# A change to a kernel

A Trainium2 kernel in Tile. Each change is traced through the code before it is run; then its result is given, and at the end why.

## The inputs

From the reference program:

~~~python
D_MODEL = 2048
BATCH = 1
SEQ = 256
DEPTH = 1
CHUNK = 64
HEAD_DIM = 128
MIX_WIDTH = D_MODEL
N_HEADS_FOX = MIX_WIDTH // (2 * HEAD_DIM)
N_HEADS_SB = MIX_WIDTH // (2 * HEAD_DIM)
WIDTH_FOX = N_HEADS_FOX * HEAD_DIM
WIDTH_SB = N_HEADS_SB * HEAD_DIM
IN_COLS = 3 * WIDTH_FOX + N_HEADS_FOX + 3 * WIDTH_SB
D_FF = ((8 * D_MODEL // 3 + 255) // 256) * 256
CONV_WIDTH = 3
Q_BLOCK = 128
EPS = 1e-6
kernel_name = "fox_stickbreak_hybrid_convffn"
_drawn_inputs = setup_inputs
def setup_inputs(seed: int = 0) -> dict:
    key = jax.random.key(seed)
    ks = jax.random.split(key, 14)
    nrm = jax.random.normal
    f32 = jnp.float32
    return {
        "x": nrm(ks[0], (BATCH, SEQ, D_MODEL), f32),
        "attn_norm": 1.0 + 0.02 * nrm(ks[1], (DEPTH, D_MODEL), f32),
        "w_in": nrm(ks[2], (DEPTH, D_MODEL, IN_COLS), f32) * D_MODEL ** -0.5,
        "b_forget": 3.0 + 0.5 * nrm(ks[3], (DEPTH, N_HEADS_FOX), f32),
        "q_norm": 1.0 + 0.02 * nrm(ks[4], (DEPTH, HEAD_DIM), f32),
        "k_norm": 1.0 + 0.02 * nrm(ks[5], (DEPTH, HEAD_DIM), f32),
        "out_norm_fox": 1.0 + 0.02 * nrm(ks[6], (DEPTH, WIDTH_FOX), f32),
        "out_norm_sb": 1.0 + 0.02 * nrm(ks[7], (DEPTH, WIDTH_SB), f32),
        "w_out": nrm(ks[8], (DEPTH, MIX_WIDTH, D_MODEL), f32) * MIX_WIDTH ** -0.5,
        "ffn_norm": 1.0 + 0.02 * nrm(ks[9], (DEPTH, D_MODEL), f32),
        "w_up": nrm(ks[10], (DEPTH, D_MODEL, 2 * D_FF), f32) * D_MODEL ** -0.5,
        "conv_w": nrm(ks[11], (DEPTH, CONV_WIDTH, 2 * D_FF), f32) * CONV_WIDTH ** -0.5,
        "conv_b": 0.02 * nrm(ks[12], (DEPTH, 2 * D_FF), f32),
        "w_down": nrm(ks[13], (DEPTH, D_FF, D_MODEL), f32) * D_FF ** -0.5,
    }
def setup_inputs(seed=0):
    import zlib
    import numpy as np
    out = dict(_drawn_inputs(seed))
    spreads = {}
    factors = {'q_norm': 6.291,
     'k_norm': 5.396,
     'out_norm_fox': 5.074,
     'out_norm_sb': 5.313,
     'ffn_norm': 4.844,
     'conv_b': 5.169}
    for name, (base, spread) in spreads.items():
        noise = np.random.default_rng([zlib.crc32(name.encode()), seed]).standard_normal(out[name].shape)
        drawn = base * np.exp(spread * noise) if base else spread * noise
        out[name] = __import__('jax').numpy.asarray(drawn.astype(out[name].dtype))
    for name, factor in factors.items():
        out[name] = (out[name] * factor).astype(out[name].dtype)
    return out
~~~

## The kernel

This version passes the check below.

~~~python
from collections import deque
from contextlib import ExitStack, nullcontext
import concourse.bass as bass
import concourse.tile as tile
from concourse import mybir
from concourse._compat import with_exitstack
F32 = mybir.dt.float32
F32R = mybir.dt.float32r
AF = mybir.ActivationFunctionType
ALU = mybir.AluOpType
AX = mybir.AxisListType
P = 128
D = 2048
S = 256
NT = S // P
KT = D // P
HD = 128
NH = 8
WF = NH * HD
IN_COLS = 6 * WF + NH
DFF = 5632
NFT = DFF // P
EPS = 1e-6
BIG = -1.0e30
QSCALE = HD ** -0.5
C_ID, C_TRI, C_ONE = (P * i for i in range(3))
C_ROW = 3 * P
R_A, R_B, R_C, R_01, R_2, R_3, R_H = 0, 1, 2, 3, 4, 5, 6
C_MF = C_ROW + R_H + NH
C_MS, C_NTRI, C_NONE = (C_MF + P * i for i in range(1, 4))
C_COLS = C_MF + 4 * P
AHEAD = 200
WINDOW = 2
FFN_PARTS = [(max(f, 0), f + 8) for f in range(-4, NFT - 4, 8)]
@with_exitstack
def hybrid_layer(
    ctx: ExitStack,
    tc: tile.TileContext,
    x: bass.AP,
    attn_norm: bass.AP,
    w_in: bass.AP,
    b_forget: bass.AP,
    q_norm: bass.AP,
    k_norm: bass.AP,
    out_norm_fox: bass.AP,
    out_norm_sb: bass.AP,
    w_out: bass.AP,
    ffn_norm: bass.AP,
    w_up: bass.AP,
    conv_w: bass.AP,
    conv_b: bass.AP,
    w_down: bass.AP,
    cst: bass.AP,
    out: bass.AP,
):
    nc = tc.nc
    act, dve = nc.scalar, nc.vector
    act.preload_act_table_set("natural_log_exp_and_others")
    xf = x.rearrange("b s d -> (b s) d")
    of = out.rearrange("b s d -> (b s) d")
    wi, wo, wu, wd = w_in[0], w_out[0], w_up[0], w_down[0]
    const = ctx.enter_context(tc.tile_pool(name="const", bufs=1))
    big = ctx.enter_context(tc.tile_pool(name="big", bufs=1))
    small = ctx.enter_context(tc.tile_pool(name="small", bufs=4))
    psa = ctx.enter_context(tc.tile_pool(name="psa", bufs=2, space=bass.MemoryType.PSUM))
    psb = ctx.enter_context(tc.tile_pool(name="psb", bufs=2, space=bass.MemoryType.PSUM))
    def f32(t):
        return t.bitcast(F32)
    NC2 = 2 * NFT
    cs = const.tile([P, C_MF], F32, name="cs")
    prow = const.tile([50, P], F32, name="prow")
    bf = const.tile([P, NH], F32, name="bf")
    x2 = big.tile([P, NT, D], F32, name="x2")
    xt = [x2[:, t, :] for t in range(NT)]
    xp = xf.rearrange("(t p) d -> p t d", p=P)
    def load_x(k, n):
        nc.sync.dma_start(x2[:, :, k * P : (k + n) * P], xp[:, :, k * P : (k + n) * P])
    with tc.high_priority(offset=AHEAD):
        load_x(0, 2)
        nc.sync.dma_start(cs[:, :P], cst[:, :P])
        nc.sync.dma_start(prow[:KT, :], attn_norm[0].rearrange("(n p) -> n p", p=P))
    ident = cs[:, C_ID : C_ID + P]
    tri = cs[:, C_TRI : C_TRI + P]
    tri_one = cs[:, C_TRI : C_TRI + 2 * P]
    ones = cs[:, C_ONE : C_ONE + P]
    def row(i):
        return cs[:, C_ROW + i : C_ROW + i + 1]
    def load_parameters(masks):
        r0 = KT
        for src, n in (
            (ffn_norm, KT), (out_norm_fox, NH), (out_norm_sb, NH), (q_norm, 1), (k_norm, 1)
        ):
            nc.sync.dma_start(prow[r0 : r0 + n, :], src[0].rearrange("(n p) -> n p", p=P))
            r0 += n
        nc.sync.dma_start(cs[:, P:], cst[:, P:C_MF])
        nc.sync.dma_start(masks, cst[:, C_MF:])
        nc.sync.dma_start(bf, b_forget.to_broadcast([P, NH]))
    def rsqrt(out_, ss, scale, n):
        a = small.tile([P, n], F32, name="rs_a", tag=f"rs_a{n}")
        y = small.tile([P, n], F32, name="rs_y", tag=f"rs_y{n}")
        u = small.tile([P, n], F32, name="rs_u", tag=f"rs_u{n}")
        dve.tensor_scalar(a, ss, scale, EPS, op0=ALU.mult, op1=ALU.add)
        act.activation(y, a, AF.Ln)
        act.activation(y, y, AF.Exp, scale=-0.5)
        dve.tensor_tensor(u, a, y, op=ALU.mult)
        dve.tensor_tensor(u, u, y, op=ALU.mult)
        dve.tensor_scalar(u, u, -0.5, 1.5, op0=ALU.mult, op1=ALU.add)
        dve.tensor_tensor(out_, y, u, op=ALU.mult)
    pcol = const.tile([P, 50], F32, name="pcol")
    ga = const.tile([P, KT], F32, name="ga")
    g_ffn = pcol[:, KT : 2 * KT]
    g_fox, g_sb = pcol[:, 2 * KT : 2 * KT + NH], pcol[:, 2 * KT + NH : 2 * KT + 2 * NH]
    g_q, g_k = pcol[:, 48:49], pcol[:, 49:50]
    def columns(dst, rows, n):
        pp = psb.tile([P, 512], F32, name="pp", tag="t")
        nc.tensor.transpose(pp[:, :n], rows, ident[:n, :n])
        dve.tensor_copy(dst, pp[:, :n])
    hT = big.tile([P, KT, 2, S], F32R, name="hT")
    def transposed_split(k, g):
        ps = psb.tile([P, 2, S], F32, name="ps_x", tag="t")
        for j in range(2):
            for t in range(NT):
                nc.tensor.transpose(
                    ps[:, j, t * P : (t + 1) * P], xt[t][:, (k + j) * P : (k + j + 1) * P], ident
                )
        for j in range(2):
            i = k + j
            act.activation(hT[:, i, 0, :], ps[:, j, :], AF.Identity, scale=g[:, i : i + 1])
            dve.scalar_tensor_tensor(
                hT[:, i, 1, :], ps[:, j, :], g[:, i : i + 1], f32(hT[:, i, 0, :]),
                op0=ALU.mult, op1=ALU.subtract,
            )
    def sums_of_squares(ss, c):
        for t in range(NT):
            junk = late.tile([P, 512], F32, name="junk", tag="raw", bufs=4)
            act.activation(junk, xt[t][:, c * 512 : (c + 1) * 512], AF.Square, accum_out=ss[:, t, c : c + 1])
    def token_factors(ss, n):
        rstd = const.tile([P, NT], F32, name=f"rstd{n}")
        ssum = small.tile([P, NT], F32, name="ssum", tag="ssum")
        dve.tensor_reduce(ssum, ss, axis=AX.X, op=ALU.add)
        rsqrt(rstd, ssum, 1.0 / D, NT)
        dg = []
        for t in range(NT):
            dg.append(small.tile([P, P], F32, name="dg", tag="dg", bufs=2))
            dve.tensor_scalar(dg[t], ident, rstd[:, t : t + 1], None, op0=ALU.mult)
        return rstd, dg
    def in_every_partition(dg, n, pool):
        R = pool.tile([P, S], F32, name=f"R{n}")
        pr = psb.tile([P, S], F32, name="pr", tag="t")
        for t in range(NT):
            nc.tensor.matmul(pr[:, t * P : (t + 1) * P], ones, dg[t], start=t == 0, stop=t == NT - 1)
        dve.tensor_copy(R, pr)
        return R
    waiting = deque()
    def step():
        for g in list(waiting)[:WINDOW]:
            if next(g, g) is g:
                waiting.remove(g)
    def finish():
        while waiting:
            step()
    def load(src, into=None):
        raw = into if into is not None else wraw.tile([P, 2048], F32, name="w_raw", tag="w_raw")
        a, b = src.shape[1:]
        nc.sync.dma_start(raw[:, : a * b].rearrange("p (a b) -> p a b", a=a), src)
        return raw
    def split(raw, a, b):
        hi = whi.tile([P, 2048], F32R, name="w_hi", tag="w_hi")
        lo = wlo.tile([P, 2048], F32R, name="w_lo", tag="w_lo")
        n = a * b
        act.copy(hi[:, :n], raw[:, :n])
        dve.tensor_tensor(lo[:, :n], raw[:, :n], f32(hi[:, :n]), op=ALU.subtract)
        return (
            hi[:, :n].rearrange("p (a b) -> p a b", a=a),
            lo[:, :n].rearrange("p (a b) -> p a b", a=a),
        )
    def weights(src, a, b):
        with tc.high_priority(offset=AHEAD):
            return split(load(src), a, b)
    def rows_of(w, k0, n, c0, cols):
        return w[k0 * P : (k0 + n) * P, c0 : c0 + cols].rearrange("(k p) c -> p k c", p=P)
    def in_three(accs, parts, n, lhs, starts, stops):
        hi, lo = parts
        order = [(i, l, hi) for i in range(n) for l in range(2)] + [(i, 0, lo) for i in range(n)]
        for j, (i, l, r) in enumerate(order):
            for t, o in enumerate(accs):
                nc.tensor.matmul(
                    o, lhs(i, l, t), r[:, i, :], start=starts and j == 0,
                    stop=stops and j == 3 * n - 1, skip_group_check=len(accs) == 1 and not starts,
                )
    def of_half(h, part, t):
        return h[:, part, t * P : (t + 1) * P]
    def token_major(lhs, w, k0, nk, c0, cols, pieces=None, before=None):
        acc = psa.tile([P, NT, 512], F32, name="acc", tag="acc")
        k = 0
        for n in pieces or [4] * (nk // 4):
            if before:
                before(k, n)
            parts = weights(rows_of(w, k0 + k, n, c0, cols), n, cols)
            in_three(
                [acc[:, t, :cols] for t in range(NT)], parts, n,
                lambda i, part, t: of_half(lhs(k + i), part, t), k == 0, k + n == nk,
            )
            k += n
            step()
        return acc
    def from_features(acc, parts, kh, n=8):
        hi, lo = parts
        for i0 in range(0, 8, n):
            for i in range(i0, i0 + n):
                k = 8 * kh + i
                for j in range(2):
                    nc.tensor.matmul(
                        acc[:, j, :], hi[:, i, j * P : (j + 1) * P],
                        hT[:, k].rearrange("p a b -> p (a b)"), start=k == 0, stop=False,
                    )
            for i in range(i0, i0 + n):
                k = 8 * kh + i
                for j in range(2):
                    nc.tensor.matmul(
                        acc[:, j, S:], lo[:, i, j * P : (j + 1) * P], hT[:, k, 0, :],
                        start=False, stop=k == KT - 1,
                    )
    def feature_major(w, c0, pool, tag):
        acc = pool.tile([P, 2, 512], F32, name="pu", tag=tag)
        for kh in range(2):
            from_features(acc, weights(rows_of(w, 8 * kh, 8, c0, 2 * P), 8, 2 * P), kh)
            step()
        return acc
    def summed(pool, acc, tag, **kw):
        t2 = pool.tile([P, 2, S], F32, name="t2", tag=tag, **kw)
        with tc.high_priority(offset=2 * AHEAD):
            act.copy(t2, acc[:, :, S:])
            dve.tensor_tensor(t2, acc[:, :, :S], t2, op=ALU.add)
        return t2
    with ExitStack() as actx:
        at = actx.enter_context(tc.tile_pool(name="at", bufs=1))
        pss = actx.enter_context(tc.tile_pool(name="pss", bufs=2, space=bass.MemoryType.PSUM))
        tmp = actx.enter_context(tc.tile_pool(name="tmp", bufs=2))
        wraw = actx.enter_context(tc.tile_pool(name="wraw", bufs=3))
        whi = actx.enter_context(tc.tile_pool(name="whi", bufs=2))
        wlo = actx.enter_context(tc.tile_pool(name="wlo", bufs=2))
        late = actx.enter_context(tc.tile_pool(name="late", bufs=1))
        def project(c0, cols, **kw):
            return token_major(lambda k: hT[:, k], wi, 0, KT, c0, cols, **kw)
        def scaled(dst, ps, t):
            act.activation(dst, ps, AF.Identity, scale=rstd1[:, t : t + 1])
        def to_heads(dst, rows, t, scale):
            ps = psb.tile([P, 4, P], F32, name="ps_h", tag="t")
            for h in range(4):
                nc.tensor.transpose(ps[:, h, :], rows[:, h * HD : (h + 1) * HD], ident)
            act.activation(dst[:, :, t * P : (t + 1) * P], ps, AF.Identity, scale=scale)
        def fox_rows(acc, dst, g):
            rows = []
            for t in range(NT):
                raw = late.tile([P, 512], F32, name="raw", tag="raw", bufs=4)
                scaled(raw, acc[:, t, :], t)
                rows.append(raw)
            for t in range(NT):
                raw = rows[t]
                r3 = raw.rearrange("p (h d) -> p h d", h=4)
                sq = late.tile([P, 512], F32, name="sq", tag="raw", bufs=4)
                dve.tensor_tensor(sq, raw, raw, op=ALU.mult)
                ss = small.tile([P, 4], F32, name="ss", tag="ss")
                dve.tensor_reduce(ss, sq.rearrange("p (h d) -> p h d", h=4), axis=AX.X, op=ALU.add)
                r = small.tile([P, 4], F32, name="r", tag="r")
                rsqrt(r, ss, 1.0 / HD, 4)
                dve.tensor_tensor(r3, r3, r.unsqueeze(2).to_broadcast([P, 4, HD]), op=ALU.mult)
            yield
            yield
            for t in range(NT):
                to_heads(dst, rows[t], t, g)
                yield
        oT = [late.tile([P, 2, S], F32R, name=f"oT{h}") for h in range(2 * NH - 4)]
        oT += [hT[:, KT - 4 + i] for i in range(4)]
        ssq = [late.tile([P, S], F32, name=f"ssq{i}") for i in range(2)]
        def attended(po, h, g, group):
            o = oT[group * NH + h]
            act.activation(o[:, 0, :], po, AF.Identity, scale=g[:, h : h + 1])
            dve.scalar_tensor_tensor(
                o[:, 1, :], po, g[:, h : h + 1], f32(o[:, 0, :]), op0=ALU.mult, op1=ALU.subtract
            )
            if h == 0:
                act.activation(ssq[group], po, AF.Square)
            else:
                sq = tmp.tile([P, S], F32, name="osq", tag="t1", bufs=3)
                act.activation(sq, po, AF.Square)
                dve.tensor_tensor(ssq[group], ssq[group], sq, op=ALU.add)
        def opening(k, n):
            if k % 4 and k > 2:
                return
            n = 2 if k < 4 else 4
            with tc.high_priority(offset=AHEAD):
                if k == 0:
                    columns(ga, prow[:KT, :], KT)
                else:
                    load_x(k, n)
                for j in range(k, k + n, 2):
                    transposed_split(j, ga)
        acc_q0 = project(0, 512, pieces=(2,) * 8, before=opening)
        masks = late.tile([P, 4 * P], F32, name="masks", tag="raw", bufs=4)
        load_parameters(masks)
        ss1 = const.tile([P, NT, 4], F32, name="ss1")
        for c in range(4):
            sums_of_squares(ss1, c)
        rstd1, dg1 = token_factors(ss1, 1)
        columns(pcol, prow, 50)
        identR = at.tile([P, P], F32R, name="identR")
        masksR = at.tile([P, 4 * P], F32R, name="masksR")
        dve.tensor_copy(identR, ident)
        dve.tensor_copy(masksR, masks)
        maskS, ntri = masksR[:, P : 2 * P], masksR[:, 2 * P :]
        mask2 = f32(masksR[:, :P]).unsqueeze(1).to_broadcast([P, 2, P])
        gq = const.tile([P, 1], F32, name="gq")
        dve.tensor_scalar(gq, g_q, QSCALE, None, op0=ALU.mult)
        def heads_tile(name):
            return at.tile([P, 4, S], F32, name=name, tag="qk", bufs=4)
        qT0 = heads_tile("qA0")
        waiting.append(fox_rows(acc_q0, qT0, gq))
        step()
        vA = at.tile([P, NT, WF], F32, name="vA")
        lf = at.tile([P, 2, NT, NH], F32, name="lf")[:, 0]
        for j in range(3):
            acc = project(2 * WF + 344 * j, 344)
            n = 344 if j < 2 else 336
            for t in range(NT):
                scaled(vA[:, t, 344 * j : 344 * j + n], acc[:, t, :n], t)
                if j == 2:
                    dve.scalar_tensor_tensor(
                        lf[:, t, :], acc[:, t, 336:344], rstd1[:, t : t + 1], bf,
                        op0=ALU.mult, op1=ALU.add,
                    )
        chi = at.tile([P, S], F32R, name="chi")
        cL = at.tile([P, S], F32R, name="cL")
        cR = at.tile([P, S], F32, name="cR")
        def gates():
            la = tmp.tile([P, NT, NH], F32, name="la", tag="la")
            act.activation(la, lf, AF.Abs)
            act.activation(la, la, AF.Exp, scale=-1.0)
            act.activation(la, la, AF.Ln, bias=1.0)
            dve.scalar_tensor_tensor(lf, lf, 0.0, la, op0=ALU.min, op1=ALU.subtract)
            lrep = tmp.tile([P, NT, 16, NH], F32, name="lrep", tag="t1", bufs=3)
            for t in range(NT):
                dve.tensor_copy(lrep[:, t], lf[:, t, :].unsqueeze(1).to_broadcast([P, 16, NH]))
            yield
            pc = psb.tile([P, 512], F32, name="pc", tag="t")
            l0 = lrep[:, 0].rearrange("p a b -> p (a b)")
            l1 = lrep[:, 1].rearrange("p a b -> p (a b)")
            nc.tensor.matmul(pc[:, :S], l0, tri_one, start=True, stop=False)
            nc.tensor.matmul(pc[:, P:S], l1, tri, start=False, stop=True)
            clo = tmp.tile([P, S], F32, name="clo", tag="t1", bufs=3)
            act.copy(chi, pc[:, :S])
            dve.tensor_tensor(clo, pc[:, :S], f32(chi), op=ALU.subtract)
            ct = tmp.tile([P, S], F32, name="ct", tag="t1", bufs=3)
            dve.tensor_scalar(ct, clo, row(R_B), row(R_C), op0=ALU.mult, op1=ALU.add)
            dve.scalar_tensor_tensor(cL, f32(chi), row(R_A), ct, op0=ALU.mult, op1=ALU.add)
            ct2 = tmp.tile([P, S], F32, name="ct2", tag="t1", bufs=3)
            dve.tensor_scalar(ct2, clo, row(R_3), row(R_01), op0=ALU.mult, op1=ALU.add)
            dve.scalar_tensor_tensor(cR, f32(chi), row(R_2), ct2, op0=ALU.mult, op1=ALU.add)
        waiting.append(gates())
        step()
        def fox_head(h, qT, kT, first):
            while any(g in waiting for g in first):
                yield
            cRh = tmp.tile([P, S], F32R, name="cRh", tag="cRh")
            dve.tensor_scalar(cRh, cR, row(R_H + h), None, op0=ALU.mult)
            yield
            ps = pss.tile([P, 3, P], F32, name="ps_s", tag="s")
            q, k = qT[:, h % 4, :], kT[:, h % 4, :]
            s0, s1 = ps[:, 0, :], ps[:, 1:3, :].rearrange("p a b -> p (a b)")
            nc.tensor.matmul(s0, q[:, :P], k[:, :P], start=True, stop=False)
            nc.tensor.matmul(s1, q[:, P:], k, start=False, stop=False)
            nc.tensor.matmul(s0, cL[:, :P], cRh[:, :P], start=False, stop=False)
            nc.tensor.matmul(s1, cL[:, P:], cRh, start=False, stop=True)
            diagonal = ps[:, 0::2, :]
            dve.tensor_tensor(diagonal, diagonal, mask2, op=ALU.add)
            nm = small.tile([P, NT], F32, name="nm", tag="nm")
            dve.tensor_reduce(nm[:, 0:1], s0, axis=AX.X, op=ALU.max, negate=True)
            dve.tensor_reduce(nm[:, 1:2], s1, axis=AX.X, op=ALU.max, negate=True)
            l = small.tile([P, NT], F32, name="l", tag="l")
            pr = tmp.tile([P, 3, P], F32, name="pr", tag="pr")
            p0, p1 = pr[:, 0, :], pr[:, 1:3, :].rearrange("p a b -> p (a b)")
            act.activation(p0, s0, AF.Exp, bias=nm[:, 0:1], accum_out=l[:, 0:1])
            act.activation(p1, s1, AF.Exp, bias=nm[:, 1:2], accum_out=l[:, 1:2])
            rl = small.tile([P, NT], F32, name="rl", tag="rl")
            dve.reciprocal(rl, l)
            dve.tensor_scalar(p0, p0, rl[:, 0:1], None, op0=ALU.mult)
            dve.tensor_scalar(p1, p1, rl[:, 1:2], None, op0=ALU.mult)
            yield
            yield
            pt = pss.tile([P, 3, P], F32, name="ps_p", tag="s")
            for i in range(3):
                nc.tensor.transpose(pt[:, i, :], pr[:, i, :], ident)
            pT = tmp.tile([P, 3, P], F32, name="pT", tag="pT")
            act.copy(pT, pt)
            yield
            po = psb.tile([P, S], F32, name="ps_o", tag="t")
            hs = slice(h * HD, (h + 1) * HD)
            nc.tensor.matmul(po, vA[:, 0, hs], pT[:, 0:2, :].rearrange("p a b -> p (a b)"), start=True, stop=False)
            nc.tensor.matmul(po[:, P:], vA[:, 1, hs], pT[:, 2, :], start=False, stop=True)
            attended(po, h, g_fox, 0)
        for half in range(2):
            if half:
                qT = heads_tile("qA1")
                waiting.append(fox_rows(project(512, 512), qT, gq))
                step()
            else:
                qT = qT0
            kT = heads_tile(f"kA{half}")
            waiting.append(fox_rows(project(WF + 512 * half, 512), kT, g_k))
            step()
            first = list(waiting)
            for h in range(4 * half, 4 * half + 4):
                waiting.append(fox_head(h, qT, kT, first))
        B0 = 3 * WF + NH
        R1 = in_every_partition(dg1, 1, at)
        R1q = at.tile([P, S], F32, name="R1q")
        dve.tensor_scalar(R1q, R1, QSCALE, None, op0=ALU.mult)
        def sb_heads(c0, scale, name):
            dst = heads_tile(name)
            for i in range(0, 4, 2):
                acc = feature_major(wi, c0 + i * P, psa, "acc")
                t2 = summed(tmp, acc, "t2", bufs=1)
                dve.tensor_tensor(
                    dst[:, i : i + 2, :], t2, scale.unsqueeze(1).to_broadcast([P, 2, S]), op=ALU.mult
                )
            return dst
        def sb_head(h, qT, kT, v):
            q, k = qT[:, h % 4, :], kT[:, h % 4, :]
            ps = pss.tile([P, 3, P], F32, name="ps_z", tag="s")
            z0, z1 = ps[:, 0:2, :].rearrange("p a b -> p (a b)"), ps[:, 2, :]
            zz = ps.rearrange("p a b -> p (a b)")
            mm = nc.tensor.matmul
            mm(z0, k[:, :P], q, start=True, stop=False)
            mm(z1, k[:, P:], q[:, P:], start=False, stop=False)
            mm(ps[:, 0, :], identR, maskS, start=False, stop=False)
            mm(z1, identR, maskS, start=False, stop=True)
            e = tmp.tile([P, 3 * P], F32, name="e", tag="pr")
            act.activation(e, zz, AF.Abs)
            act.activation(e, e, AF.Exp, scale=-1.0)
            act.activation(e, e, AF.Ln, bias=1.0)
            sp = tmp.tile([P, 3 * P], F32, name="sp", tag="sp", bufs=1)
            dve.scalar_tensor_tensor(sp, zz, 0.0, e, op0=ALU.max, op1=ALU.add)
            sps = tmp.tile([P, 2, 3 * P], F32R, name="sps", tag="sps")
            act.copy(sps[:, 0, :], sp)
            dve.tensor_tensor(sps[:, 1, :], sp, f32(sps[:, 0, :]), op=ALU.subtract)
            yield
            for i in range(2):
                s = sps[:, i, :]
                mm(z0, ntri[:, :P], s[:, : 2 * P], start=False, stop=False, skip_group_check=True)
                mm(ps[:, 1, :], ntri[:, P:], s[:, 2 * P :], start=False, stop=False, skip_group_check=True)
                mm(z1, ntri[:, :P], s[:, 2 * P :], start=False, stop=i == 1, skip_group_check=True)
            w = tmp.tile([P, 3, P], F32, name="w", tag="pT")
            act.activation(w, ps, AF.Exp)
            yield
            po = psb.tile([P, S], F32, name="ps_o", tag="t")
            hs = slice((h % 4) * HD, (h % 4 + 1) * HD)
            mm(po, v[:, 0, hs], w[:, 0:2, :].rearrange("p a b -> p (a b)"), start=True, stop=False)
            mm(po[:, P:], v[:, 1, hs], w[:, 2, :], start=False, stop=True)
            attended(po, h, g_sb, 1)
        for half in range(2):
            qT = sb_heads(B0 + 512 * half, R1q, f"qB{half}")
            kT = sb_heads(B0 + WF + 512 * half, R1, f"kB{half}")
            v = at.tile([P, NT, 512], F32, name=f"vB{half}", tag="vB", bufs=1)
            acc = project(B0 + 2 * WF + 512 * half, 512)
            for t in range(NT):
                scaled(v[:, t, :], acc[:, t, :], t)
            for h in range(4 * half, 4 * half + 4):
                waiting.append(sb_head(h, qT, kT, v))
        ss2 = const.tile([P, NT, 4], F32, name="ss2")
        def next_rows(c):
            for k in range(4 * c, 4 * c + 4, 2):
                transposed_split(k, g_ffn)
            yield
        for group in range(2):
            rg = const.tile([P, NT], F32, name=f"rg{group}")
            if group == 1:
                finish()
            for c in range(4):
                acc = token_major(lambda k: oT[group * NH + k], wo, group * NH, NH, 512 * c, 512)
                if c == 0:
                    pg = psb.tile([P, NT], F32, name="pg", tag="t")
                    for t in range(NT):
                        nc.tensor.matmul(
                            pg[:, t : t + 1], ssq[group][:, t * P : (t + 1) * P], ones[:, 0:1],
                            start=t == 0, stop=t == NT - 1,
                        )
                    rsqrt(rg, pg, 1.0 / WF, NT)
                for t in range(NT):
                    xs = xt[t][:, c * 512 : (c + 1) * 512]
                    dve.scalar_tensor_tensor(
                        xs, acc[:, t, :], rg[:, t : t + 1], xs, op0=ALU.mult, op1=ALU.add
                    )
                if group == 1:
                    sums_of_squares(ss2, c)
                    waiting.append(next_rows(c))
    rstd2, dg2 = token_factors(ss2, 2)
    ccol = const.tile([P, 4, NC2], F32, name="ccol")
    wlo = ctx.enter_context(tc.tile_pool(name="wlo2", bufs=3))
    whi = ctx.enter_context(tc.tile_pool(name="whi2", bufs=3))
    wraw = ctx.enter_context(tc.tile_pool(name="wraw2", bufs=4))
    wsum = ctx.enter_context(tc.tile_pool(name="wsum", bufs=1))
    ff = ctx.enter_context(tc.tile_pool(name="ff", bufs=2))
    fu = ctx.enter_context(tc.tile_pool(name="fu", bufs=1))
    psf = ctx.enter_context(tc.tile_pool(name="psf", bufs=2, space=bass.MemoryType.PSUM))
    crow = ff.tile([NC2, 4, P], F32, name="crow", tag="val", bufs=1)
    nc.sync.dma_start(crow[:, :3, :], conv_w[0].rearrange("w (n p) -> n w p", p=P))
    nc.sync.dma_start(crow[:, 3, :], conv_b[0].rearrange("(n p) -> n p", p=P))
    up = [fu.tile([P, 2, 2 + S], F32, name=f"up{i}") for i in range(2)]
    for u in up:
        dve.memset(u[:, :, 0:2], 0.0)
    tokens = []
    def parameters():
        tokens.append(in_every_partition(dg2, 2, const))
        pc = psb.tile([P, 4, NC2], F32, name="pcc", tag="t")
        for i in range(4):
            nc.tensor.transpose(pc[:, i, :], crow[:, i, :], ident[:NC2, :NC2])
        dve.tensor_copy(ccol, pc)
    steps = []
    def new_step(load, sums, prepare, matmuls, follow=None):
        steps.append((load, sums, prepare, matmuls, follow))
    class Part:
        def __init__(self, f_lo, f_hi):
            self.f_lo, self.f_hi = f_lo, f_hi
            self.pairs, self.gates, self.sums = [], [], []
            self.done = 0
    def convolved(ps, f0, tag, bufs):
        u = up[f0 // 2 % 2 ^ (f0 >= NFT)]
        yield
        t2 = ff.tile([P, 2, S], F32, name="t2", tag="t2")
        act.copy(t2, ps[:, :, S:])
        dve.tensor_tensor(t2, ps[:, :, :S], t2, op=ALU.add)
        R = tokens[0].unsqueeze(1).to_broadcast([P, 2, S])
        dve.tensor_tensor(u[:, :, 2:], t2, R, op=ALU.mult)
        yield
        yield
        a = ff.tile([P, 2, S], F32, name=tag, tag=tag, bufs=bufs)
        taps = [ff.tile([P, 2, S], F32, name="tap", tag="t2") for _ in range(2)]
        for j in range(2):
            f = f0 + j
            act.activation(
                a[:, j, :], u[:, j, 2:], AF.Identity,
                scale=ccol[:, 2, f : f + 1], bias=ccol[:, 3, f : f + 1],
            )
        for w in range(2):
            for j in range(2):
                f = f0 + j
                act.activation(
                    taps[w][:, j, :], u[:, j, w : w + S], AF.Copy, scale=ccol[:, w, f : f + 1]
                )
        yield
        for tap in taps:
            dve.tensor_tensor(a, a, tap, op=ALU.add)
        return a
    def gate_follows(part, ps, f0):
        a = yield from convolved(ps, f0, "gate", 4)
        yield
        act.activation(a, a, AF.Silu)
        part.gates.append(a)
    T5, S2, S4, T7 = (0, 1), (1, 1), (1, 0), (0, 0)
    def val_follows(part, ps, f0):
        a = yield from convolved(ps, NFT + f0, "val", 1)
        gate = part.gates[(f0 - part.f_lo) // 2]
        dve.tensor_tensor(gate, gate, a, op=ALU.mult)
        yield
        g2 = ff.tile([P, 2, 2, S], F32R, name="g2", tag="g2", bufs=7)
        act.copy(g2[:, 0], gate)
        yield
        dve.tensor_tensor(g2[:, 1], gate, f32(g2[:, 0]), op=ALU.subtract)
        part.pairs.append(g2)
        half = len(part.gates) // 2
        if f0 == part.f_hi - 2:
            both = [(part.gates[n], part.gates[n + half]) for n in range(half)]
            for g1, g2 in both:
                a11, a21 = g1[:, :, :P], g1[:, :, P:]
                a12, a22 = g2[:, :, :P], g2[:, :, P:]
                dve.tensor_tensor(a11, a11, a21, op=ALU.subtract)
                dve.tensor_tensor(a21, a21, a22, op=ALU.subtract)
                dve.scalar_tensor_tensor(a22, a11, -1.0, a22, op0=ALU.mult, op1=ALU.subtract)
                dve.tensor_tensor(a12, a12, a22, op=ALU.add)
            yield
            for gs in both:
                s = ff.tile([P, 2, 2, 2, S], F32R, name="s", tag="s")
                for i, g in enumerate(gs):
                    act.copy(s[:, 0, i], g)
                part.sums.append(s)
            yield
            for s, gs in zip(part.sums, both):
                for i, g in enumerate(gs):
                    dve.tensor_tensor(s[:, 1, i], g, f32(s[:, 0, i]), op=ALU.subtract)
    def up_pieces(part, f0, follows):
        c0 = f0 * P + (DFF if follows is val_follows else 0)
        cell = []
        def piece(kh):
            mem = {}
            def loads():
                mem["raw"] = load(rows_of(wu, 8 * kh, 8, c0, 2 * P))
            def prepare():
                mem["parts"] = split(mem["raw"], 8, 2 * P)
            def matmuls():
                if kh == 0:
                    cell.append(psa.tile([P, 2, 512], F32, name="pu", tag="acc"))
                from_features(cell[0], mem["parts"], kh, 8 if c0 else 4)
            new_step(loads, None, prepare, matmuls, (lambda: follows(part, cell[0], f0)) if kh else None)
        piece(0)
        yield
        piece(1)
        yield
    def added(c, ps, t, op=ALU.add, final=False):
        xs = xt[t][:, c : c + 512]
        dve.tensor_tensor(xs, xs, ps, op=op)
        if final:
            nc.sync.dma_start(of[t * P : (t + 1) * P, c : c + 512], xs)
        yield
    def down_in_seven(part, c0, final=False):
        nk = (part.f_hi - part.f_lo) // 2
        w11, w12, w21, w22 = (
            rows_of(wd, part.f_lo + nk * h, nk, c0 + i * 512, 512) for h in range(2) for i in range(2)
        )
        mem = {}
        def of_pairs(h, t):
            return lambda i, p, _: part.pairs[(nk * h + i) // 2][:, p, i % 2, t * P : (t + 1) * P]
        def of_sums(q):
            n, t = q
            return lambda i, p, _: part.sums[i // 2][:, p, n, i % 2, t * P : (t + 1) * P]
        def plus(into, src):
            nc.gpsimd.dma_start(
                mem[into][:, : nk * 512].rearrange("p (a b) -> p a b", a=nk), src, accum_op=ALU.add
            )
        def product(bank, new, lhs, weights, to, op=ALU.add, load_=None, sums=None, then=None):
            t, h = to
            def loads():
                for name, src in load_ or ():
                    mem[name] = load(src)
            def prepare():
                mem["parts", bank, to] = split(mem[weights], nk, 512)
                if then:
                    then()
            def matmuls():
                if new:
                    pool, tag = (psf, "a") if bank == "bank_a" else (psb, "t")
                    mem[bank] = pool.tile([P, 512], F32, name=bank, tag=tag)
                in_three([mem[bank]], mem["parts", bank, to], nk, lhs(), new, True)
            done = mem["done", to] = mem.get(("done", to), to == (1, 0)) + 1
            new_step(
                loads, sums, prepare, matmuls,
                lambda: added(c0 + 512 * h, mem[bank], t, op, final and done == 2),
            )
        def sum_of(a, b, into, then=None):
            def sums():
                if into not in mem:
                    mem[into] = wsum.tile([P, 2048], F32, name="w_sum", tag="w_sum")
                w, x, y = (mem[m][:, : nk * 512] for m in (into, a, b))
                dve.tensor_tensor(w, x, y, op=ALU.add)
                if then:
                    then()
            return sums
        product("bank_a", True, lambda: of_pairs(0, 0), "11", (0, 0), load_=[("11", w11)])
        yield
        product("bank_c", True, lambda: of_pairs(1, 0), "21", (0, 0), load_=[("21", w21)])
        yield
        product("bank_b", True, lambda: of_sums(T5), "w", (1, 1), load_=[("12", w12)], sums=sum_of("11", "12", "w", lambda: plus("12", w22)))
        yield
        product("bank_a", False, lambda: of_sums(S2), "w", (0, 1), ALU.subtract, [("22", w22)], sum_of("w", "22", "w"), lambda: plus("w", w21))
        yield
        product("bank_a", False, lambda: of_sums(T7), "12", (1, 1), ALU.subtract)
        yield
        product("bank_b", False, lambda: of_sums(S4), "22", (0, 1))
        yield
        product("bank_a", False, lambda: of_pairs(1, 1), "w", (1, 0))
        yield
    def down_plain(part, c, final=False):
        n = (part.f_hi - part.f_lo) // 4
        cell = []
        def piece(kh):
            mem = {}
            def loads():
                mem["raw"] = load(rows_of(wd, part.f_lo + 4 * kh, 4, c, 512))
            def prepare():
                mem["parts"] = split(mem["raw"], 4, 512)
            def matmuls():
                if kh == 0 and final:
                    acc = psa.tile([P, NT, 512], F32, name="acc", tag="acc")
                    cell.extend(acc[:, t, :] for t in range(NT))
                elif kh == 0:
                    cell.extend(psf.tile([P, 512], F32, name="bank_a", tag="a") for _ in range(NT))
                in_three(
                    cell, mem["parts"], 4,
                    lambda i, p, t: of_half(part.pairs[2 * kh + i // 2][:, :, i % 2], p, t),
                    kh == 0, kh == n - 1,
                )
            def follow():
                for t in range(NT):
                    yield from added(c, cell[t], t, final=final)
            new_step(loads, None, prepare, matmuls, follow if kh == n - 1 else None)
        for kh in range(n):
            piece(kh)
            yield
    last = None
    for f_lo, f_hi in FFN_PARTS:
        part = Part(f_lo, f_hi)
        pieces = [
            p for f in range(f_lo, f_hi, 2) for follows in (gate_follows, val_follows)
            for p in [up_pieces(part, f, follows)] * 2
        ]
        behind = deque(g for c in (0, 1024) for g in [down_in_seven(last, c)] * 7 if last)
        for i, piece in enumerate(pieces):
            next(piece)
            if i >= 16 - 14 and behind:
                next(behind.popleft())
        last = part
    for c in (0, 1024):
        halves = [down_plain(last, c + i * 512, final=True) for i in range(2)]
        for g in halves + halves:
            next(g)
    ctx.enter_context(
        tc.manual_schedule(
            engines={mybir.EngineType.PE, mybir.EngineType.DVE, mybir.EngineType.Activation, mybir.EngineType.SP}
        )
    )
    LOAD, SUM, SPLIT = 6, 4, 2
    following = []
    def follow():
        following[:] = [g for g in following if next(g, g) is not g]
    for n in range(-LOAD, len(steps) + 8):
        def at(ahead, what):
            if 0 <= n + ahead < len(steps) and steps[n + ahead][what]:
                return steps[n + ahead][what]()
        with tc.high_priority(offset=2 * AHEAD) if n < 0 else nullcontext():
            at(LOAD, 0)
            follow()
            at(SPLIT, 2)
            follow()
            at(SUM, 1)
            at(0, 3)
            if n >= 0:
                step()
            if n == 1:
                parameters()
            follows = at(0, 4)
            if follows:
                following.append(follows)
def _constants():
    import numpy as np
    c = np.zeros((P, C_COLS), np.float32)
    i, j = np.arange(P)[:, None], np.arange(P)[None, :]
    c[:, C_ID : C_ID + P] = i == j
    c[:, C_TRI : C_TRI + P] = i <= j
    c[:, C_ONE : C_ONE + P] = 1.0
    c[:, C_NTRI : C_NTRI + P] = np.where(i >= j, -1.0, 0.0)
    c[:, C_NONE : C_NONE + P] = -1.0
    c[:, C_MF : C_MF + P] = np.where(j > i, BIG, 0.0)
    c[:, C_MS : C_MS + P] = np.where(i >= j, BIG, 0.0)
    p = np.arange(P)
    r = c[:, C_ROW:C_MF]
    r[:, R_A] = p < 8
    r[:, R_B] = (p >= 8) & (p < 16)
    r[:, R_C] = (p >= 16) & (p < 32)
    r[:, R_01] = p < 16
    r[:, R_2] = np.where((p >= 16) & (p < 24), -1.0, 0.0)
    r[:, R_3] = np.where((p >= 24) & (p < 32), -1.0, 0.0)
    for h in range(NH):
        r[:, R_H + h] = (p % NH == h) & (p < 32)
    return c
_INS = [
    "x", "attn_norm", "w_in", "b_forget", "q_norm", "k_norm", "out_norm_fox", "out_norm_sb",
    "w_out", "ffn_norm", "w_up", "conv_w", "conv_b", "w_down",
]
_OUTS = [((1, S, D), "float32")]
def kernel(**inputs):
    import numpy as _np
    import concourse.bacc as _bacc
    import concourse.tile as _tile
    from concourse import mybir as _mybir
    from concourse.bass_utils import run_bass_kernel_spmd as _run
    nc = _bacc.Bacc("TRN2", target_bir_lowering=False, num_devices=1)
    given = {name: _np.ascontiguousarray(inputs[name]) for name in _INS}
    given["cst"] = _constants()
    arrays, args = {}, []
    for name, a in given.items():
        arrays[f"in_{name}_dram"] = a
        args.append(nc.dram_tensor(f"in_{name}_dram", a.shape, _mybir.dt.from_np(a.dtype), kind="ExternalInput").ap())
    for i, (shape, dtype) in enumerate(_OUTS):
        dt = _mybir.dt.from_np(_np.dtype(dtype))
        args.append(nc.dram_tensor(f"out_{i}_dram", shape, dt, kind="ExternalOutput").ap())
    with _tile.TileContext(nc) as tc:
        hybrid_layer(tc, *args)
    r = _run(nc, [arrays], core_ids=[0])
    got = tuple(r.results[0][f"out_{i}_dram"] for i in range(len(_OUTS)))
    return got[0]
~~~

## The check

Each version is built for the chip and then run in the instruction-level simulator with its race detector on. The run must end, and the outputs must be finite and agree with the reference within bounds. A version can fail by a data race, a semaphore race, a deadlock, NaN or inf, wrong values, a read of memory that it has not written, or a refusal by the build. The simulator fills memory that was never written with NaN and refuses most reads of bytes that still belong to an earlier tile. Tile gives a tile its slot at its first write; tiles of one tag take their slots in the order in which the code first writes them, while other ready work may be reordered; a deadlock over slots is found when the kernel is built.

## Change 1, to the kernel above

~~~diff
--- before.py
+++ after.py
@@ -31,7 +31,7 @@
 C_COLS = C_MF + 4 * P
 AHEAD = 200
 WINDOW = 2
-FFN_PARTS = [(max(f, 0), f + 8) for f in range(-4, NFT - 4, 8)]
+FFN_PARTS = [(f, min(f + 8, NFT)) for f in range(0, NFT, 8)]
 @with_exitstack
 def hybrid_layer(
     ctx: ExitStack,
@@ -696,23 +696,22 @@
         for kh in range(n):
             piece(kh)
             yield
-    last = None
+    behind = deque()
     for f_lo, f_hi in FFN_PARTS:
         part = Part(f_lo, f_hi)
         pieces = [
             p for f in range(f_lo, f_hi, 2) for follows in (gate_follows, val_follows)
             for p in [up_pieces(part, f, follows)] * 2
         ]
-        behind = deque(g for c in (0, 1024) for g in [down_in_seven(last, c)] * 7 if last)
         for i, piece in enumerate(pieces):
             next(piece)
-            if i >= 16 - 14 and behind:
-                next(behind.popleft())
-        last = part
-    for c in (0, 1024):
-        halves = [down_plain(last, c + i * 512, final=True) for i in range(2)]
-        for g in halves + halves:
-            next(g)
+            for _ in range((0, 0, 1, 1, 1, 1, 1, 1)[i] if len(pieces) < 16 else int(i > 1)):
+                if behind:
+                    next(behind.popleft())
+        if f_hi < NFT:
+            behind.extend(g for c in (0, 1024) for g in [down_in_seven(part, c)] * 7)
+    for of_last in [None] * 8 + [0, 1, 2, 3]:
+        next(down_plain(part, 512 * of_last, final=True) if of_last is not None else behind.popleft())
     ctx.enter_context(
         tc.manual_schedule(
             engines={mybir.EngineType.PE, mybir.EngineType.DVE, mybir.EngineType.Activation, mybir.EngineType.SP}
~~~

### Trace

1. The hunks, in order.
   - `FFN_PARTS` becomes (0,8), (8,16), (16,24), (24,32), (32,40), (40,44). The short part of 4 features moves from first to last.
   - The driver loop now has one shared `behind` queue. A part of 16 pieces pops one down step after each piece with i > 1. A part of 8 pieces pops with counts (0,0,1,1,1,1,1,1). Parts with `f_hi < NFT` add 14 entries.
   - The tail takes 8 remaining entries from `behind`, then four `down_plain` steps at columns 0, 512, 1024 and 1536. It touches psa tag "acc", wraw2, w_sum, and ff tags "g2", "gate" and "s".

2. Counts. A part of 8 features has 4 f values × 2 follows × 2 = 16 pieces and 14 pops at i = 2..15, which matches the 2 × 7 entries added by the part before. Part 0 finds the deque empty. Part (40,44) has 8 pieces and pops 6, and 14 − 6 = 8 matches `[None] * 8`. The generator given to `extend` is consumed at once, so it binds the right `part`. No `StopIteration` arises.

3. `down_plain` with part (40,44): n = 4 // 4 = 1. One `next` registers piece 0, with start at kh == 0, stop at kh == n-1 == 0, and `follow` set. The discarded generator has nothing left to register. `part.pairs[0..1]` cover its 4 features, and the rows are 40..43. The sum over features is complete: five parts through seven products, one plainly.

4. PSUM in the tail. Each plain step takes one "acc" tile of two banks, from two slots. The step at s has both of its adds emitted in the two `follow()` calls of s+1, and the tile that reuses its slot is first written at s+2. The adds of D13 come in the `follow()` after its step, before those of P0, so each output DMA follows all the earlier adds to its columns. This closes.

5. Are `pairs` ready for part 0, which has no down step behind U15? With U15 at step n, U0, U1 and U2 take n+1..n+3 and D0 takes n+4. `val_follows` advances twice a step, and its seventh call, in the first `follow()` of n+4, writes `g2[:, 1]` and appends the pair. The matmul call `at(0, 3)` comes later in n+4. Sums are first used by D2 at n+8, after their ninth call at n+5. This closes.

6. Number the end of the list. Let U7, the last up piece of part (40,44), be step n. At i = 7 one pop follows it, so D5 is n+1. Then D6 = n+2, D7 = n+3, D8 = n+4, D9 = n+5, D10 = n+6, D11 = n+7, D12 = n+8, D13 = n+9, and P0 = n+10. D0..D6 belong to column 0 and D7..D13 to column 1024, all of part (32,40).

7. w_raw and w_sum there. Raw tiles near the end are "22" (split at n-1), then 11', 21', 12' and 22' for D7..D10. At most these four are live together, in 4 slots. 11' ends at n+1, so later loads proceed; SP only waits behind finished work. The new w_sum tile of D9 is written at n+1 (SUM = 4 ahead), and the old tile's last split, for D6, was emitted at n. No cycle is found.

8. "g2" has bufs=7: part (32,40) holds 4 and part (40,44) adds 2, so 6 are live. "gate" holds 4, and part (40,44) needs 2, after the sums of (32,40) have been split. Both fit.

9. Does part (40,44) still write `s` tiles? The guard is `if f0 == part.f_hi - 2`, which is true at f0 = 42, although the part goes through `down_plain`. `half = 2 // 2 = 1`, so one `ff.tile([P, 2, 2, 2, S], F32R, name="s", tag="s")` is written by `act.copy(s[:, 0, i], g)`. The tag has the pool's bufs=2. Part (32,40) has 4 gates, half = 2, so its two `s` tiles hold both slots.

10. When is the copy emitted? The generator registered at n takes calls 1,2 in n+1, 3,4 in n+2, 5,6 in n+3 and 7,8 in n+4. Call 7 appends the pair and combines the gates, and ends at a yield. Call 8, the second `follow()` of n+4, makes the `s` copies on ScalarE.

11. When are the old `s` tiles last read? `of_sums` is used by indices 2, 3, 4 and 5 of each seven. For column 1024 those are D9 (n+5), D10 (n+6), D11 (n+7) and D12 (n+8). With nk = 4, `part.sums[i // 2]` reads both tiles in each. Neither slot can be freed before the matmuls of D12.

12. Can D12 run before the copy? `SPLIT` is 2: the split of D11 is emitted at n+5 and that of D12 at n+6. Each starts with `act.copy(hi[:, :n], raw[:, :n])` on ScalarE, after the `s` copy of n+4. `tc.manual_schedule` names Activation, PE, DVE and SP, so their order is as written, and the Trainium skill's page on PSUM says that the ScalarE queue is strict FIFO. The `s` copy waits for D12 on PE, D12 waits for its hi copy on ScalarE, and that copy sits behind the `s` copy. The cycle closes.

13. Did the earlier arrangement avoid this? There the last part had 16 pieces: U15 at n, D13 at n+1, and its `s` copies at n+4, after all readers of the old sums. The parts before (40,44) in the new list keep that spacing. Only the short last part, with eight down steps still waiting, meets it.

14. Weighing. Counts, coverage, accumulators and output order hold. The ScalarE copy into tag "s" at n+4 needs a slot whose last reader depends on later ScalarE work. This is independent of timing, and slot cycles are found when the kernel is built, before any value is computed. The forecast is a deadlock.

Verdict before the run: it deadlocks (chance of passing: 4 in 100).

### Result

The version deadlocked.

~~~text
DeadlockException: Deadlock detected!
Tile w_raw_8991 (needed by I-8992, InstDMACopy from kernel.py::165) is waiting for a slot of tag 'w_raw' (without tag= or offset=, a tile's tag is its name) of pool 'wraw2' (bufs=4); all of that tag's slots are held by w_raw_8807, w_raw_8828, w_raw_8940, w_raw_8969.
Tile s_8953 (needed by I-8954, InstTensorCopy from kernel.py::585) is waiting for a slot of tag 's' (without tag= or offset=, a tile's tag is its name) of pool 'ff' (bufs=2); all of that tag's slots are held by s_8484, s_8487.
If the tiles on a line above must be live at the same time, raise bufs= for their tag or give some of them another tag.
  line 785, in kernel: with _tile.TileContext(nc) as tc:
~~~

## Trying a fix

Steps 9 to 12 found it: s_8953, from line 585, is the short part's unused sum tile; s_8484 and s_8487 await D12. w_raw_8991 is likely a blocked follower. The new `FFN_PARTS` sets it off; a repair can spare the `down_plain` part those sums.

~~~diff
--- before.py
+++ after.py
@@ -570,5 +570,5 @@
         part.pairs.append(g2)
         half = len(part.gates) // 2
-        if f0 == part.f_hi - 2:
+        if f0 == part.f_hi - 2 and part.f_hi < NFT:
             both = [(part.gates[n], part.gates[n + half]) for n in range(half)]
             for g1, g2 in both:
~~~

Parts ending below NFT still build their sums; (40,44) no longer requests tag "s", so the hi copies for D11 and D12 are not behind it. `down_plain` reads only `pairs`, appended before the guard. Recounting w_raw gives at most four live tiles: P2's load at n+6 follows the split of 12' at n+5, P3's the split of 22' at n+6. A hidden slot cycle or value fault in the tail is the remaining risk, judged small. Chance of passing: 92 in 100.

The patched version gave wrong values.

~~~text
output 0 (1, 256, 2048): relative error 2.006e-01 (under 2e-2 is asked for); farthest at (0, 42, 1888): -11.760146141052246 for 21.339752197265625
~~~

### A second try, on top of the first

The deadlock is gone; the first cause and patch were sound, and a second fault it hid now shows as relative error 2.006e-01. In `down_in_seven`, D10's `sum_of("w", "22", "w")` overwrites the tile that D9 splits. The loop runs a split 2 steps ahead, a sum 4 ahead. With a step between, D10's sum shares the iteration of D9's split, and `at(SPLIT, 2)` precedes `at(SUM, 1)`. The change's `[None] * 8` makes them adjacent at n+5 and n+6: the sum comes at n+2, the split at n+3. D9 multiplies the wrong matrix, feeding the (1,1) bank of columns 1536 to 2047, where 1888 lies, and D12 accumulates on that bank. A repair can put one step between them. P0 can serve: column 0 ends with D6. Changing `SUM` would shift every part.

~~~diff
--- before.py
+++ after.py
@@ -711,5 +711,5 @@
         if f_hi < NFT:
             behind.extend(g for c in (0, 1024) for g in [down_in_seven(part, c)] * 7)
-    for of_last in [None] * 8 + [0, 1, 2, 3]:
+    for of_last in [None] * 4 + [0] + [None] * 4 + [1, 2, 3]:
         next(down_plain(part, 512 * of_last, final=True) if of_last is not None else behind.popleft())
     ctx.enter_context(
~~~

D9 stays at n+5, P0 takes n+6 and D10 n+7, so D9's split and D10's sum both fall at n+3, split first. P0's pairs are ready by n+4, and D6's add at n+3 precedes its output. Raw tiles stay within four slots: the load of 22' at n+1 waits on SP for 11', whose sum needs only earlier loads. PSUM slots are free by then. An unseen order fault in the tail remains possible. Chance of passing: 93 in 100.

The patched version passed the check.

The run confirms both patches together under the check; the patched version was not run on a chip. They cure both faults: the unused sum tile is no longer asked for, and D9's split comes before D10's sum. What is given up is only the run of eight adjacent down steps, since P0 moves in among them. Column 0 has U5 between D2 and D3 and needs no mending. The first forecast judged a hidden value fault small, yet one followed.

## Why change 1 failed

The work that frees a slot must not depend on work that stands later on the engine that waits for the slot. That rule comes from the fixed order of `tc.manual_schedule` and the number of slots. Before the change the last part had 16 pieces: D13 stood at U15+1, before its `s` copies at U15+4.

The second rule concerns one tile used twice. `sum_of("11", "12", "w", ...)` and `sum_of("w", "22", "w")` write the same bytes, and the split for D9 must read the first result. Tile orders accesses as the code writes them, so a sum written before that split becomes its input, with no race to report. With the sum 4 steps ahead and the split 2, the two products need at least one other step between them.

Before the change every seven ran behind a part of 16 pieces, where an up piece stood between each two down steps. P0 now does that work.

On a chip. The build stops while the instructions are being ordered, so no program exists and nothing reaches a chip.

The trace in hindsight. The forecast of a deadlock was right, and steps 9 to 12 decided it. Step 7 is false in "SP only waits behind finished work": the plain load at n+6 needs the slot that D11's split at n+5 frees, behind the stuck copy. Its check of w_sum compared the new tile with the old one only, and missed that D10's sum at n+2 overwrites what D9's split reads at n+3. Step 14 weighed counts, coverage, accumulators and output order, none of which shows this. The wrong values of the first try brought it out, and the patched version passed with P0 between the two.

To carry over. When a change reorders or shortens parts of a software pipeline under a fixed per-engine order, compare each new tile's first write with the last reader of the slots it needs, and check whether that reader depends on later work of the writing engine. Include tiles that the shortened part writes but never reads. Where a tile is rewritten in place, recount the distance between the steps as well: the rewrite must still be written after the last read of the old contents.
